# A change to a kernel

A Trainium2 kernel in raw Bass. Each change is traced through the code before it is run; then its result is given, and at the end why.

## The inputs

From the reference program:

~~~python
D_MODEL = 2048
BATCH = 1
SEQ = 256
DEPTH = 1
D_RNN = 2048
RNN_HEADS = 16
RNN_BLOCK = D_RNN // RNN_HEADS
CONV_WIDTH = 4
LRU_C = 8.0
MLA_HEADS = 16
Q_LORA = 512
KV_LORA = 512
QK_NOPE = 128
QK_ROPE = 64
V_HEAD = 128
ROPE_THETA = 10000.0
Q_BLOCK = 128
PEER_HEADS = 8
N_KEYS = 128
N_EXPERTS = N_KEYS * N_KEYS
D_KEY = 256
PEER_TOPK = 16
PEER_CHUNK = 128
DN_ALPHA = (2.0 * DEPTH) ** 0.25
DN_BETA = (8.0 * DEPTH) ** -0.25
LN_EPS = 1e-5
RMS_EPS = 1e-6
IN_WIDTHS = (D_RNN, D_RNN, Q_LORA, KV_LORA, QK_ROPE, D_MODEL, D_MODEL)
IN_COLS = sum(IN_WIDTHS)
IN_SPLITS = tuple(int(v) for v in np.cumsum(IN_WIDTHS)[:-1])
kernel_name = "hybrid_rglru_mla_peer_deepnorm_adaln"
~~~

The reference program's inputs, by name, type and shape:

~~~text
x: float32 [1, 256, 2048]
c: float32 [1, 2048]
positions: int32 [1, 256]
w_ada: float32 [1, 2048, 12288]
b_ada: float32 [1, 12288]
w_in: float32 [1, 2048, 9280]
conv_w: float32 [1, 4, 2048]
conv_b: float32 [1, 2048]
w_rg_a: float32 [1, 16, 128, 128]
b_rg_a: float32 [1, 2048]
w_rg_x: float32 [1, 16, 128, 128]
b_rg_x: float32 [1, 2048]
rg_lambda: float32 [1, 2048]
w_rnn_out: float32 [1, 2048, 2048]
q_norm_g: float32 [1, 512]
w_uq: float32 [1, 512, 3072]
kv_norm_g: float32 [1, 512]
w_ukv: float32 [1, 512, 4096]
w_mla_out: float32 [1, 2048, 2048]
w_o: float32 [1, 2048, 2048]
ln1_g: float32 [1, 2048]
ln1_b: float32 [1, 2048]
peer_wq: float32 [1, 2048, 2048]
peer_keys: float32 [1, 2, 128, 128]
peer_u: float32 [1, 16384, 2048]
peer_v: float32 [1, 16384, 2048]
ln2_g: float32 [1, 2048]
ln2_b: float32 [1, 2048]
~~~

## The kernel

This version passes the check below. Parts that the changes do not touch are left out, as marked.

~~~python
import math
from contextlib import ExitStack
import numpy as np
import concourse.bass as bass
from concourse import mybir
F32 = mybir.dt.float32
F32R = mybir.dt.float32r
U32 = mybir.dt.uint32
I32 = mybir.dt.int32
ALU = mybir.AluOpType
ACT = mybir.ActivationFunctionType
AX_X = mybir.AxisListType.X
P = 128
D = 2048
S = 256
NT = S // P
KT = D // P
HEADS = 16
RANK = 512
LT = RANK // P
NOPE, ROPE, VH = 128, 64, 128
CONV = 4
PH, NK, TOPK = 8, 128, 16
EXPERTS = PH * TOPK
ALPHA = 2.0 ** 0.25
LN_EPS, RMS_EPS = 1e-5, 1e-6
SM_SCALE = (NOPE + ROPE) ** -0.5
GELU_C, GELU_S = 0.044715, 2.0 * math.sqrt(2.0 / math.pi)
C_XR, C_GR, C_QC, C_KVC = 0, D, 2 * D, 2 * D + RANK
C_KR = C_KVC + RANK
C_GRNN = C_KR + ROPE
C_GMLA = C_GRNN + D
NORM_ROWS = ("ln1_g", "ln1_b", "ln2_b", "ln2_g")
UNIT = 2048
# ... lines 35 to 40 stand in the diff
FRONT, ARENA = 20480, 32520
K_ID, K_MASK, K_ROT, K_IOTA, K_INVF, K_ONES, K_END = 0, 128, 512, 640, 656, 657, 785
def constants():
    c = np.zeros((P, K_END), np.float32)
    c[:, K_ID:K_ID + P] = np.eye(P)
    tri = np.where(np.arange(P)[None, :] <= np.arange(P)[:, None], 0.0, -1e30)
    c[:, K_MASK:K_MASK + P] = tri
    c[:, K_MASK + 2 * P:K_MASK + 3 * P] = tri
    half = ROPE // 2
    for o in (0, ROPE):
        for m in range(half):
            c[o + m + half, K_ROT + o + m] = -1.0
            c[o + m, K_ROT + o + half + m] = 1.0
    c[:, K_IOTA:K_IOTA + TOPK] = np.arange(TOPK)
    freq = np.float32(10000.0) ** (-np.arange(0, ROPE, 2, dtype=np.float32) / np.float32(ROPE))
    c[:, K_INVF] = np.concatenate([freq] * 4)
    c[:, K_ONES:K_ONES + P] = 1.0
    return c
IN_COLS = [C_QC, C_KVC] + [c + 512 * g for g in range(4) for c in (C_XR, C_GR)]
IN_COLS += [C_GRNN + 512 * g for g in range(4)] + [C_GMLA + 512 * g for g in range(4)]
def unit_rows(w, cols, width=512):
    v = w.reshape(4, 4, P, w.shape[1])
    u = np.stack([v[:, :, :, c:c + width] for c in cols])
    return np.ascontiguousarray(u.transpose(0, 1, 3, 2, 4)).reshape(len(cols) * 4 * P, 4 * width)
def columns_of(*vectors):
    return np.ascontiguousarray(np.concatenate([np.reshape(v, (-1, P)) for v in vectors]).T)
def layouts(a):
    w_in, w_ada = a["w_in"][0], a["w_ada"][0]
    first = w_ada[:, :2 * D].reshape(2, RING, 2, P, 2, 4, 512).transpose(5, 0, 1, 3, 2, 4, 6)
    uq = a["w_uq"][0].reshape(LT, P, HEADS, NOPE + ROPE)
    ukv = a["w_ukv"][0].reshape(LT, P, HEADS, NOPE + VH)
    kr = w_in[:, C_KR:C_KR + ROPE].reshape(KT, P, ROPE).transpose(1, 0, 2)
# ... lines 73 to 79 stand in the diff
        "w_in_u": unit_rows(w_in, IN_COLS), "w_gr_u": unit_rows(w_in, (C_GR, C_GR + 256), 256),
        "w_kr": np.concatenate([kr, kr], axis=2).reshape(P, KT * 2 * ROPE),
        "w_uqr": uq[:, :, :, NOPE:].transpose(1, 0, 2, 3).reshape(P, LT * HEADS * ROPE),
        "w_uq_h": uq[:, :, :, :NOPE].transpose(2, 1, 0, 3).reshape(HEADS * P, LT * NOPE),
        "w_uk_h": ukv[:, :, :, :NOPE].transpose(2, 1, 0, 3).reshape(HEADS * P, LT * NOPE),
        "w_uv_p": ukv[:, :, :, NOPE:].reshape(LT, P, HEADS // 2, 2 * VH).transpose(2, 1, 0, 3).reshape(HEADS // 2 * P, LT * 2 * VH),
        "w_rg": gates.transpose(1, 0, 3, 2, 4).reshape(4 * 2 * P, 4 * P),
        "keysT": a["peer_keys"][0].transpose(2, 0, 1).reshape(P, 2 * NK),
    }
    for n in ("w_rnn_out", "w_mla_out", "w_o", "peer_wq"):
        out[n + "_u"] = unit_rows(a[n][0], wide)
    for n in ("ln1_g", "ln1_b", "ln2_g", "ln2_b", "peer_u", "peer_v"):
        out[n] = a[n]
    return {n: np.ascontiguousarray(v) for n, v in out.items()}
DOTS_STEPS, TOPK_STEPS = 12, 25
class Chain:
    def __init__(self, eng, sem):
        self.eng, self.sem, self.base, self.n = eng, sem, 0, 0
# ... lines 98 to 103 left out
    def enter(self, i, first, per):
        self.kept, self.per = self.base + self.n, per
        self.base, self.n = i * per + (self.kept - first * per), 0
# ... lines 107 to 109 left out
def build(nc, t, out):
    with ExitStack() as ctx:
        def sem(name):
            return ctx.enter_context(nc.semaphore(name))
        with nc.sbuf_tensor("front", [P, FRONT], F32) as front, nc.sbuf_tensor("arena", [P, ARENA], F32) as arena:
            pass
        split = {n: ctx.enter_context(nc.sbuf_tensor(f"split_{n}", [P, words], F32R)) for n, words in (
            ("ring", RING * UNIT), ("f0", 2 * D), ("between0", 2 * D), ("pada", 2 * D), ("ht", KT * S), ("w0", 4096), ("w1", 4096), ("between1", 2048),
            ("hg", KT * S), ("g0", KT * S), ("between2", KT * S), ("ot", KT * S))}
        ps = ctx.enter_context(nc.psum_tensor("ps", [P, 8, 512], F32))
        R_RING, R_MODS, R_PADA = 0, 8192, 16384
        R_HT, R_WORK, R_HG, R_G, R_OT, R_SM = 0, 4096, 14336, 18432, 26624, 30720
        def at(off, n):
            return arena[:, off:off + n]
# ... lines 124 to 132 left out
        ring = [infront(R_RING + UNIT * s, UNIT) for s in range(RING)]
        ring3 = [r.rearrange("p (t c) -> p t c", t=4) for r in ring]
        mods = [infront(R_MODS + D * i, D) for i in range(4)]
        pada = [infront(R_PADA + D * i, D) for i in range(2)]
        hT = at3(R_HT, KT, S)
        acc = at(R_G + KT * S, 2 * D).rearrange("p (j h c) -> p j h c", j=4, h=2)
        early_flat = [at(R_HG, D), at(R_HG + D, D), mods[0], pada[0], pada[1], mods[1]]
        early_w = [p.rearrange("p (t c) -> p t c", t=4) for p in early_flat]
# ... lines 141 to 143 left out
        ones = cst[:, K_ONES:K_ONES + P]
# ... lines 145 to 151 left out
        cact = at(small(16), 16)
# ... lines 153 to 172 left out
        W = R_WORK
        qcT, kvT = at3(W, LT, S), at3(W + 1024, LT, S)
        cosT, sinT, krT = (at(W + o, S) for o in (2048, 2304, 2560))
        qkn = [at(W + 2816 + 2 * S * i, 2 * S) for i in range(2)]
        uqr = at3(R_G, LT, HEADS * ROPE)
        o_qr, o_qrs = R_G + 4096, R_G + 6144
        vv = [at3(R_OT + S * h, NT, VH) for h in range(HEADS)]
        sc = at(W + 4352, 384)
        pT = at3(W + 4736, 3, P)
        sq2 = [at3(W + 5120, LT, S), at3(W + 6144, LT, S)]
        rs2 = [at(W + 7168, S), at(W + 7424, S)]
        pt = [at(W + 7680 + S * i, S) for i in range(5)]
        krraw = at(W + 8960, S)
        rt = at(W + 9600, S)
        uq_flat = [at(W + 5120 + 512 * b, LT * NOPE) for b in range(2)]
        uk_flat = [at(W + 6144 + 512 * b, LT * NOPE) for b in range(2)]
        uv_flat = at(W + 7168, LT * 2 * VH)
        uq = [w.rearrange("p (k c) -> p k c", k=LT) for w in uq_flat]
        uk = [w.rearrange("p (k c) -> p k c", k=LT) for w in uk_flat]
# ... lines 192 to 197 stand in the diff
        o_acc2 = R_MODS + 4096
        ada_raw2 = [at(W + 1024 * i, 1024) for i in range(4)]
        XR, GR = R_MODS + 4096, R_MODS + 5120
        XC, RR, II, TP = (R_PADA + 1024 * i for i in range(4))
        GT = W + 8192
        wg_flat = [at(R_G + 3072 + 512 * k, 512) for k in range(2)]
        wg = at(R_G + 3072, 1024).rearrange("p (g h c) -> p g h c", g=2, h=4)
        def quad(off, j):
            return infront(off + S * j, S)
        x1 = [at(W + D * i, D) for i in range(NT)]
        h2 = [at(W + 2 * D + D * i, D) for i in range(NT)]
        keysT = at3(W + 8448, 2, P)
        stage, cand, onehot = at(W + 9216, 2 * NK), at3(W + 9472, TOPK, TOPK), at3(W + 9728, 2 * TOPK, TOPK)
        tk = [R_SM + 2 + K_MASK]
        def tk_at(n):
# ... lines 213 to 218 left out
        wo_t = [at(R_OT + 1024 * b, 1024) for b in range(2)]
        S_HT, S_HG, S_OT, S_MIX = (
            (split[h][:, :], split[l][:, :], off) for h, l, off in (
                ("f0", "ht", R_HT), ("w1", "hg", R_HG), ("ht", "ot", R_OT), ("w1", "g0", R_G)))
# ... lines 223 to 229 left out
        whi = [split["pada"][:, UNIT * i:UNIT * (i + 1)] for i in range(2)]
        wlo = [split["ring"][:, UNIT * i:UNIT * (i + 1)] for i in range(RING)]
        reused = [pada[1], mods[0], at(R_G, D), at(R_G + D, D)]
        wslot = ring + [pada[0]] + reused + [at(R_G + 3 * D, D), mods[3]] + reused + [pada[0]]
# ... lines 234 to 237 left out
        ln2 = [at(R_G + 2 * D, D), at(R_OT, D)]
        ln_t = at(R_OT + D, D)
        norm_rows = arena[0:4, R_G + 2 * D:R_G + 3 * D]
        zeros = colA
        zeros4 = zeros.unsqueeze(1).to_broadcast([P, 4, P])
        qT = [at3(R_G + KT * S + 1024 * i, 4, S) for i in range(2)]
        uslot = [at(R_HG, D), at(R_HG + D, D), mods[1], mods[2]] + ring
        vslot = [at(R_G + 3 * D, D)] + reused + [pada[0], at(R_HT, D), at(R_HT + D, D)]
        first_u = (0, 1, 2, 3, 4, 5, 6, 7, 0, 1, 2, 3, 4, 5, 6, 7)
        diag = [at(W + 8192 + P * i, P) for i in range(8)]
        in_cst, in_par, in_pos, in_xT, in_kr = (sem(n) for n in ("in_cst", "in_par", "in_pos", "in_xT", "in_kr"))
        in_ring = [sem(f"in_ring{i}") for i in range(RING)]
        in_head = [sem(f"in_head{i}") for i in range(2)]
        in_wg, in_x2, in_ln1, in_rows, in_keys = (sem(n) for n in ("in_wg", "in_x2", "in_ln1", "in_rows", "in_keys"))
        rows_need, rows_ok, ln2_rows_ok = (sem(n) for n in ("rows_need", "rows_ok", "ln2_rows_ok"))
        in_ln_cols = sem("in_ln_cols")
        in_wq = {u: sem(f"in_wq{u}") for u in (4, 5, 6, 7, 8, 9, 10, 15)}
        half_done, score0_done, half_ok, h2T1_out = (sem(n) for n in ("half_done", "score0_done", "half_ok", "h2T1_out"))
        in_early = [sem(f"in_early{i}") for i in range(6)]
        in_uv = sem("in_uv")
        halves_used = sem("halves_used")
        in_ada = [sem(f"in_ada{i}") for i in range(3)]
        in_ada2 = [sem(f"in_ada2_{i}") for i in range(4)]
        mod_used, col_ok = sem("mod_used"), sem("col_ok")
        in_u = [sem(f"in_u{i}") for i in range(8)]
        in_v = [sem(f"in_v{i}") for i in range(8)]
        dve_s, act_s, pool_s = sem("dve_self"), sem("act_self"), sem("pool_self")
        rope_ok = sem("rope_ok")
        pool_gate, dve_gate = sem("pool_gate"), sem("dve_gate")
        ada_used = sem("ada_used")
        sigc_ok, y_need, y_ok = (sem(n) for n in ("sigc_ok", "y_need", "y_ok"))
        r_ok, sin_ok = sem("angles_ok"), sem("sin_ok")
        acc_ok, modc_done, hT_ok = (sem(n) for n in ("acc_ok", "modc_done", "hT_ok"))
        unit_used, out_act, out_dve = (sem(n) for n in ("unit_used", "out_act", "out_dve"))
        kr_done, kr_out, krot_done, kr_ok = (sem(n) for n in ("kr_done", "kr_out", "krot_done", "kr_ok"))
        sq_ok, ssq_done, std_ok, lat_ok = (sem(n) for n in ("sq_ok", "ssq_done", "std_ok", "lat_ok"))
        in_uqr, q_done, q_out, q_rot, q_rotout = (sem(n) for n in ("in_uqr", "q_done", "q_out", "q_rot", "q_rotout"))
        h_qk, h_qkout, h_v, h_vout = (sem(f"h_{n}") for n in ("qk", "qkout", "v", "vout"))
        h_s, h_neg, h_exp, h_p, h_t, h_tout, h_o, h_oout = (sem(f"h_{n}") for n in ("s", "neg", "exp", "p", "t", "tout", "o", "oout"))
        xc_ok, gates_done, gates_out, tanh_ok, sqrt_ok, gelu_in, gelu_ok, hg_ok, in_gate_ok = (sem(n) for n in (
            "xc_ok", "gates_done", "gates_out", "tanh_ok", "sqrt_ok", "gelu_in", "gelu_ok", "hg_ok", "in_gate_ok"))
        mod_done, mod_ok, mix_ok, mix_t, mix_hi = (sem(n) for n in ("mod_done", "mod_ok", "mix_ok", "mix_t", "mix_hi"))
        var_ok, std1_ok, h2T_done, h2T_out = (sem(n) for n in ("var_ok", "std1_ok", "h2T_done", "h2T_out"))
        sc_done, sc_out, stage_ok, best_ok, gexp_ok, topk_ok, zero_ok = (sem(n) for n in (
            "sc_done", "sc_out", "stage_ok", "best_ok", "gexp_ok", "topk_ok", "zero_ok"))
        shift_ok, norm_ok, norm1_ok = sem("shift_ok"), sem("norm_ok"), sem("norm1_ok")
        decay_ok = sem("decay_ok")
        whi_ok, wlo_ok, shi_ok, slo_ok = (sem(n) for n in ("whi_ok", "wlo_ok", "shi_ok", "slo_ok"))
        dots_done, z_ok, a_ok, diag_ok, pv_done, y_done = (sem(n) for n in ("dots_done", "z_ok", "a_ok", "diag_ok", "pv_done", "y_done"))
        ln2_ok, in_out = sem("ln2_ok"), sem("in_out")
        ada_v = t["w_ada"][0].rearrange("(t p) c -> p t c", p=P)
        block = ctx.enter_context(nc.Block())
        def psblock(b):
            return ps[:, 2 * (b % 2):2 * (b % 2) + 2, :]
# ... lines 292 to 327 stand in the diff
                b = h % 2
                sp.dma_start(uq_flat[b], t["w_uq_h"][h * P:(h + 1) * P, :]).then_inc(in_head[b], 16)
                sp.dma_start(uk_flat[b], t["w_uk_h"][h * P:(h + 1) * P, :]).then_inc(in_head[b], 16)
            def value_weights(m):
                sp.dma_start(uv_flat, t["w_uv_p"][m * P:(m + 1) * P, :]).then_inc(in_uv, 16)
            def gate_weights(g):
                for k in range(2):
                    sp.dma_start(wg_flat[k], t["w_rg"][(2 * g + k) * P:(2 * g + k + 1) * P, :]).then_inc(in_wg, 16)
            def unit_load(b, s):
                sp.wait_ge(unit_used, 4 * b + s - 3)
                sp.dma_start(ring[s], input_unit(b, s)).then_inc(in_ring[s], 16)
            sp.wait_ge(lat_ok, 2)
            for h in range(2):
                head_weights(h)
            value_weights(0)
            for s in range(RING):
                unit_load(B_XR + 2, s)
# ... lines 345 to 347 left out
            for h in range(HEADS):
# ... lines 349 to 353 left out
                b = B_XR + 3 + h // 2
# ... lines 355 to 359 left out
            for b in range(B_XR + 3 + HEADS // 2, B_RNN):
                for s in range(RING):
                    unit_load(b, s)
            with sp.Fori(0, 4) as g:
                units("w_rnn_out_u", g, g + B_RNN)
            sp.dma_start(at(W + 8448, 2 * NK), t["keysT"]).then_inc(in_keys, 16)
            with sp.Fori(0, 2) as g:
                units("w_mla_out_u", g, g + B_MLA)
            sp.wait_ge(mod_used, 8 * KT)
            sp.dma_start(at3(W, NT, D), t["x"][0].rearrange("(t p) c -> p t c", p=P)).then_inc(in_x2, 16)
            sp.dma_start(ln_cols, t["ln1_c"]).then_inc(in_ln_cols, 16)
            with sp.Fori(2, 4) as g:
                units("w_mla_out_u", g, g + B_MLA)
            sp.wait_ge(unit_used, 4 * (B_RNN + 4))
            for i, n in enumerate(("ln1_g", "ln1_b")):
                sp.dma_start(ln1[i], bass.AP(t[n].tensor, t[n].offset, [[0, P], [1, D]])).then_inc(in_ln1, 16)
            with sp.Fori(0, 4) as g:
                units("w_o_u", g, g + B_O)
            def query_weights(u, landed):
# ... lines 379 to 385 stand in the diff
                query_weights(s, in_ring[s])
            for u in (4, 5, 7, 8):
                query_weights(u, in_wq[u])
            sp.wait_ge(out_dve, 14)
            query_weights(6, in_wq[6])
            sp.wait_ge(unit_used, 4 * B_WQ + 5)
            query_weights(15, in_wq[15])
            for s in range(RING):
                sp.wait_ge(unit_used, 4 * B_WQ + s + 6)
                query_weights(11 + s, in_wq[5 + s])
            sp.wait_ge(sc_done, 4)
            for i, n in enumerate(NORM_ROWS):
                sp.dma_start(norm_rows[i:i + 1, :], t[n]).then_inc(in_rows, 16)
            for T in range(NT):
# ... lines 400 to 404 left out
        def _(pool):
# ... lines 406 to 417 left out
            with pool.Fori(0, 4) as n:
# ... lines 419 to 432 left out
            def index_group(ix, H, e):
                pool.sem_inc(pool_gate, 1)
                me.do(pool.tensor_copy(ix[:, e % 8:e % 8 + GROUP], arena[:, bass.ds(H * TOPK + (o_idx + e), GROUP)].bitcast(U32)))
                me.wait()
                pool.sem_inc(pool_gate, 1)
# ... lines 438 to 467 left out
            with pool.Fori(1, last - 2) as H:
# ... lines 469 to 502 left out
        def _(pe):
            def mm(o, l, r, start, stop, **k):
                return pe.matmul(o, l, r, start=start, stop=stop, skip_group_check=True, **k)
            pe.wait_ge(in_cst, 16)
            def unit(b, s):
                o = psblock(b).rearrange("p b (h c) -> p (b h) c", h=2)
                pe.wait_ge(in_ring[s], 16 * (b + SLOT_BASE))
                w = ring[s][:, 0:1024].rearrange("p (t c) -> p t c", t=4)
                for k in range(4):
                    kt = 4 * s + k
                    for m in (2, 3):
                        last = mm(o[:, m, :], w[:, k, (m - 2) * P:(m - 1) * P], hT[:, kt, :], kt == 0 and m % 2 == 0, kt == KT - 1)
                last.then_inc(unit_used, 1)
            def early_half(j):
                pe.wait_ge(in_head[j % 2], 16 * (j // 2 + 1))
                for k in range(4):
                    kt = 4 * j + k
                    for m in range(2):
# ... lines 521 to 531 stand in the diff
                i = 3 * (j % 2) + c
                pe.wait_ge(in_early[i], 16 * (j // 2 + 1))
                for k in range(4):
                    kt = 4 * j + k
# ... lines 536 to 541 stand in the diff
                for c in range(3 if j < 3 else 2):
                    early_unit(j, c)
                pe.wait_ge(in_kr, 16)
                for kt in range(4 * j, 4 * j + 4):
                    last = mm(ps[:, 4, 0:S], krw[:, kt, :], hT[:, kt, :], False, kt == KT - 1)
                if j < 3:
                    ada_columns(j + 1)
                    early_half(j)
            last.then_inc(kr_done, 1)
            early_unit(3, 2)
            early_half(3)
            pe.wait_ge(kr_out, 1)
            mm(ps[:, 4, 0:S], cst[:, K_ROT:K_ROT + P], krraw, True, True).then_inc(krot_done, 1)
            for i in range(2):
                pe.wait_ge(sq_ok, i + 1)
                for k in range(LT):
                    last = mm(ps[:, 6 + i, 0:S], ones, sq2[i][:, k, :], k == 0, k == LT - 1)
                last.then_inc(ssq_done, 1)
            pe.wait_ge(out_act, B_XR)
            unit(B_XR + 1, 0)
# ... lines 562 to 564 left out
            for g in range(4):
                if g == 1:
                    pe.wait_ge(std_ok, 2)
                for a in range(2):
                    for k in range(LT):
                        last = mm(ps[:, 4 + g, a * S:(a + 1) * S], uqr[:, k, (2 * g + a) * P:(2 * g + a + 1) * P], qcT[:, k, :], k == 0, k == LT - 1)
                last.then_inc(q_done, 1)
            unit(B_XR + 1, 1)
            for g in range(4):
                pe.wait_ge(q_out, g + 1)
                mm(ps[:, 4 + g, :], cst[:, K_ROT:K_ROT + P], at(o_qr + 512 * g, 512), True, True).then_inc(q_rot, 1)
            unit(B_XR + 1, 2)
            unit(B_XR + 1, 3)
            pe.wait_ge(q_rotout, 4)
            pe.wait_ge(lat_ok, 2)
            def queries(h):
                b = h % 2
                pe.wait_ge(in_head[b], 32 * (h // 2 + 2))
                if h and h % 4 == 0:
                    pe.wait_ge(col_ok, h // 4)
                for k in range(LT):
                    mm(ps[:, 4, 0:S], uq[b][:, k, 0:NOPE], qcT[:, k, :], k == 0, k == LT - 1)
                for k in range(LT):
                    last = mm(ps[:, 4, S:2 * S], uk[b][:, k, :], kvT[:, k, :], k == 0, k == LT - 1)
# ... lines 589 to 596 left out
                for k in range(LT):
                    last = mm(ps[:, 7, 0:2 * VH], kvT[:, k, T * P:(T + 1) * P], uv[:, k, :], k == 0, k == LT - 1)
# ... lines 599 to 606 left out
            def scores_of(h):
# ... lines 608 to 613 left out
                half = slice(h % 2 * ROPE, (h % 2 + 1) * ROPE)
                qro = at(o_qr + S * (h // 2), S)
                for T in range(NT):
                    o = ps[:, 5, T * P:(2 * T + 1) * P]
                    n = (T + 1) * P
                    mm(o, qn[:, T * P:(T + 1) * P], kn[:, 0:n], True, False)
                    last = mm(o, qro[half, T * P:(T + 1) * P], krT[half, 0:n], False, True)
                last.then_inc(h_s, 1)
            def values(h):
                pe.wait_ge(h_tout, h + 1)
                pe.wait_ge(h_vout, min(h + 2, HEADS))
                mm(ps[:, 7, S:S + P], vv[h][:, 0, :], pT[:, 0, :], True, True)
                mm(ps[:, 7, S + P:2 * S], vv[h][:, 0, :], pT[:, 1, :], True, False)
                mm(ps[:, 7, S + P:2 * S], vv[h][:, 1, :], pT[:, 2, :], False, True).then_inc(h_o, 1)
            def gate(g, k):
                if k == 0:
                    pe.wait_ge(in_wg, 32 * (g + 1))
                    pe.wait_ge(xc_ok, g + 1)
                    pe.wait_ge(out_act, 2 * g + B_XR + 2)
                else:
                    pe.wait_ge(gates_out, 2 * g + 1)
                for m in range(4):
                    last = mm(ps[:, 2 + m // 2, (m % 2) * S:(m % 2 + 1) * S], wg[:, k, m, :], quad(XC, m), True, True)
                last.then_inc(gates_done, 1)
            def mod_columns(src, part):
                for k in range(8):
                    last = mm(ps[:, 4, 8 * part + k:8 * part + k + 1], src[:, k * P:(k + 1) * P], ones[:, 0:1], True, True)
                last.then_inc(modc_done, 1)
            def head_unit(b, s):
# ... lines 643 to 649 left out
                for k in range(4):
                    kt = 4 * s + k
                    for m in range(0 if b >= B_G else 4):
                        cols = slice(m * P, (m + 1) * P)
                        mm(o[:, m, :], wh[k // 2][:, k % 2, cols], hi[:, kt, :], kt == 0 and m % 2 == 0, False)
                        mm(o[:, m, :], wh[k // 2][:, k % 2, cols], lo[:, kt, :], False, False)
                        last = mm(o[:, m, :], wl[:, k, cols], hi[:, kt, :], False, kt == KT - 1)
                    for T in range(NT if b >= B_G else 0):
                        rows, ot = slice(T * P, (T + 1) * P), psblock(b)[:, T, :]
                        mm(ot, hi[:, kt, rows], wh[k // 2][:, k % 2, :], kt == 0, False)
                        mm(ot, hi[:, kt, rows], wl[:, k, :], False, False)
                        last = mm(ot, lo[:, kt, rows], wh[k // 2][:, k % 2, :], False, kt == KT - 1)
                last.then_inc(unit_used, 1)
            for h in range(HEADS):
                g, n = h // 4, h % 4
                b, s = B_XR + 2 + h // 2, 2 * (h % 2)
# ... lines 666 to 689 left out
            def split_blocks(b0, src, evac, ready, first=0, rounds=2, between=None, behind=None):
                hi, lo = by_tile(src[0]), by_tile(src[1])
                with pe.Fori(first, rounds) as g:
                    for k2 in range(2):
# ... lines 694 to 697 left out
                        for s in range(RING):
# ... lines 699 to 702 left out
                            for k in range(4):
                                kt = 4 * s + k
                                start, end = kt == 0, kt == KT - 1
                                for T in range(NT):
                                    rows = slice(T * P, (T + 1) * P)
                                    mm(o[:, T, :], hi[:, kt, rows], wh[:, k, :], start, False)
                                    mm(o[:, T, :], hi[:, kt, rows], wl[:, k, :], False, False)
                                    last = mm(o[:, T, :], lo[:, kt, rows], wh[:, k, :], False, end)
# ... lines 711 to 713 left out
            def modulation(ch):
# ... lines 715 to 717 left out
                for kt in range(KT):
                    last = mm(ps[:, 4 + kt // 4, kt % 4 * P:(kt % 4 + 1) * P],
# ... lines 720 to 725 left out
            def branch_blocks(first, rounds, between=None):
                split_blocks(B_G2, S_HT, lambda g, k: pe.wait_ge(out_act, g * 2 + (B_G2 + k - 1)),
                             first=first, rounds=rounds, between=between, ready=lambda s: pe.wait_ge(slo_ok, s + 1))
            def attended_blocks(first, rounds, behind):
                split_blocks(B_MLA, S_OT, lambda g, k: pe.wait_ge(out_dve, g * 2 + (5 + k)),
                             first=first, rounds=rounds, ready=lambda s: pe.wait_ge(slo_ok, 12), behind=behind)
            def output_blocks(first, rounds, behind=None):
                split_blocks(B_O, S_MIX, lambda g, k: pe.wait_ge(out_dve, g * 2 + (9 + k)),
                             first=first, rounds=rounds, ready=lambda s: pe.wait_ge(slo_ok, 12 + s + 1), behind=behind)
# ... lines 735 to 780 left out
            def query_unit(u, half=(0, 1, 2, 3), depth=(0, 1, 2, 3)):
                b, s = B_WQ + u // RING, u % RING
# ... lines 783 to 787 left out
                else:
                    pe.wait_ge(in_ring[s], 16 * (B_WQ + SLOT_BASE))
                for k in depth:
                    kt = 4 * s + k
                    for m in half:
                        last = mm(o[:, m, :], wslot3[u][:, k, m * P:(m + 1) * P], hT[:, kt, :], kt == 0 and m % 2 == 0, kt == KT - 1)
                return last
            def query_half(s, T):
                pe.wait_ge(h2T_out if T == 0 else h2T1_out, s + 1)
                for k in range(4):
                    kt = 4 * s + k
                    for m in range(2):
                        last = mm(ps[:, 0, m * S + T * P:m * S + (T + 1) * P], wslot3[s][:, k, m * P:(m + 1) * P], hT[:, kt, T * P:(T + 1) * P],
                                  kt == 0 and m == 0, kt == KT - 1)
                return last
            def scores(b):
# ... lines 804 to 808 left out
                for T in range(NT):
                    for q in range(4):
                        last = mm(ps[:, 4 + 2 * k + T, q * P:(q + 1) * P], qT[k][:, q, T * P:(T + 1) * P], keysT[:, q % 2, :], True, True)
# ... lines 812 to 815 left out
            for s in range(RING):
                pe.wait_ge(*((in_ring[s], 16 * (B_WQ + SLOT_BASE))))
# ... lines 818 to 822 left out
            for q in range(2):
                last = mm(ps[:, 2, q * P:(q + 1) * P], qT[0][:, q, 0:P], keysT[:, q, :], True, True)
# ... lines 825 to 827 left out
            for s in range(RING):
# ... lines 829 to 831 left out
            for s in range(1, RING):
                query_unit(s, (2, 3)).then_inc(unit_used, 1)
            for b in range(1, 4):
                pe.wait_ge(*((stage_ok, 1) if b == 1 else (out_act, B_RNN + b)))
                for s in range(RING):
                    query_unit(RING * b + s).then_inc(unit_used, 1)
# ... lines 838 to 840 left out
            pe.sem_inc(pv_done, 2 * GROUP)
            def products(H, T, count=TOPK, end=False):
                for e in range(count):
# ... lines 844 to 846 left out
                    for j in range(4):
                        last = mm(ps[:, 4 * T + j, :], diag[q], vslot[q][:, j * 512:(j + 1) * 512], False, end and e == TOPK - 1)
                    last.then_inc(pv_done, 1)
            def last_products(H, T, count):
                pe.wait_ge(diag_ok, H * TOPK + TOPK)
                for e in range(TOPK - count, TOPK):
                    pe.wait_ge(in_v[e % 8], H * 32 + 32)
                for j in range(4):
                    for e in range(TOPK - count, TOPK):
                        last = mm(ps[:, 4 * T + j, :], diag[e % 8], vslot[e % 8][:, j * 512:(j + 1) * 512], False, e == TOPK - 1)
                    last.then_inc(y_done, 1)
            def row_broadcast(n):
                pe.wait_ge(in_rows, 64)
                pe.wait_ge(*((ln2_rows_ok, 1) if n == 3 else (rows_need, n + 1)))
                for j in range(4):
                    last = mm(ps[:, j, :], ident[0:4, n:n + 1].to_broadcast([4, P]), norm_rows[:, j * 512:(j + 1) * 512], True, True)
                last.then_inc(rows_ok, 1)
            pe.wait_ge(zero_ok, 1)
            for T in range(NT):
                pe.wait_ge(*((out_act, B_RNN + 5) if T == 0 else (mod_ok, 4)))
                for j in range(4):
                    mm(ps[:, 4 * T + j, :], zeros, zeros4, True, False)
# ... lines 869 to 876 left out
                with pe.Fori(1 if T == 0 else PH + 4, (T + 1) * PH - 1) as H:
                    products(H, T)
                if T == 0:
                    products(PH - 1, T, end=True)
                    pe.wait_ge(pv_done, 2 * GROUP + EXPERTS)
                    pe.sem_inc(y_done, 4)
                else:
                    products(NT * PH - 1, T, count=TOPK - 2)
                    last_products(NT * PH - 1, T, 2)
        @block.scalar
        def _(act):
# ... lines 888 to 902 left out
            latent(B_QC, W, 6)
            latent(B_KVC, W + 1024, 2)
# ... lines 905 to 909 left out
            channels_out(B_XR, infront(XR, 1024))
            act.wait_ge(halves_used, 4)
# ... lines 912 to 920 left out
            def head_weight(i):
                b, s = B_SPLIT + i // RING, i % RING
                act.wait_ge(in_ring[s], 16 * (b + SLOT_BASE))
                if i == 0:
                    act.wait_ge(q_done, 4)
                else:
                    act.wait_ge(unit_used, 4 * b + s - 1 if i > 1 else 4 * B_XR + 5)
# ... lines 928 to 932 left out
                A(wh[0], ring[s][:, 0:1024], ACT.Copy)
                A(wh[1], ring[s][:, 1024:2048], ACT.Copy).then_inc(whi_ok, 1)
            head_weight(0)
            head_weight(1)
            act.wait_ge(unit_used, 4 * (B_XR + 2))
            A(infront(GR + 512, 512), ps[:, 3, :], ACT.Copy).then_inc(out_act, 1)
            def output(h):
                act.wait_ge(h_o, h + 1)
                A(at(R_OT + S * h, S), ps[:, 7, S:2 * S], ACT.Copy).then_inc(h_oout, 1)
            def probabilities(h):
# ... lines 943 to 945 left out
                A(at(W + 4736, 3 * P), ps[:, 6, 0:3 * P], ACT.Copy).then_inc(h_tout, 1)
            def gate_out(g, k):
# ... lines 948 to 951 left out
                act.sem_inc(gates_out, 1)
# ... lines 953 to 971 left out
            for h in range(HEADS):
                g, n = h // 4, h % 4
                b = B_XR + 2 + h // 2
# ... lines 975 to 981 left out
                A(at3(R_OT + S * (h - h % 2), 2, S)[:, :, h % 2 * VH:(h % 2 + 1) * VH], ps[:, 7, 0:2 * VH].rearrange("p (a c) -> p a c", a=2), ACT.Copy).then_inc(h_vout, 1)
# ... lines 983 to 1005 left out
            def weight(g, b, s):
                act.wait_ge(in_ring[s], g * 32 + 16 * (b + SLOT_BASE))
                act.wait_ge(unit_used, g * 8 + (4 * b + s - 1))
                A(whi[s % 2], ring[s], ACT.Copy).then_inc(whi_ok, 1)
            def weights(b0, evac=None, first=0, rounds=2, behind=None):
                with act.Fori(first, rounds) as g:
# ... lines 1012 to 1055 left out
            weights(B_MLA, first=1, rounds=2, behind=behind_second)
            weights(B_O, rounds=1, behind=behind_output)
            for u in (2, 3, 4, 5, 6, 7):
                weight(0, B_O + 2 + u // RING, u % RING)
# ... lines 1060 to 1072 left out
            def stage_scores(H, ahead):
                A(stage, arena[:, bass.ds(H * (2 * NK) + (R_OT + ahead * 2 * NK), 2 * NK)], ACT.Copy).then_inc(stage_ok, 1)
# ... lines 1075 to 1083 left out
            def scores_out(b):
                act.wait_ge(sc_done, b + 1)
                for T in range(NT):
                    A(at(R_OT + D * T + 512 * b, 512), ps[:, 4 + 2 * (b % 2) + T, :], ACT.Copy).then_inc(sc_out, 1)
# ... lines 1088 to 1101 left out
            act.sem_inc(sc_out, 4)
# ... lines 1103 to 1116 left out
            act.sem_inc(a_ok, 2)
# ... lines 1118 to 1145 left out
            def loop(first, end):
                with act.Fori(first, end) as H:
                    me.enter(H, first, TOPK // GROUP)
# ... lines 1149 to 1156 left out
                me.leave(end - first)
# ... lines 1158 to 1194 left out
        def _(dve):
# ... lines 1196 to 1204 left out
            me.do(TT(cact, colB[:, 0:16], sigc, ALU.mult))
            me.wait()
            def softplus():
                me.do(TS(lt[3], lam_c, -1.0, None, ALU.mult))
                me.wait()
                me.do(TT(lt[0], lt[3], lam_c, ALU.max))
                me.wait()
                dve.sem_inc(y_need, 1)
                dve.wait_ge(y_ok, 1)
                me.do(TS(lt[2], lt[1], 2.0, None, ALU.add))
                me.wait()
                me.do(V.reciprocal(lt[2], lt[2]))
                me.wait()
                me.do(TT(lt[1], lt[1], lt[2], ALU.mult))
                me.wait()
                me.do(TT(lt[2], lt[1], lt[1], ALU.mult))
                me.wait()
                me.do(TS(lt[4], lt[2], 1.0 / 19.0, None, ALU.mult))
                me.wait()
                for k in range(17, 2, -2):
                    me.do(STT(lt[4], lt[4], 1.0 / k, lt[2], ALU.add, ALU.mult))
                    me.wait()
                me.do(STT(lt[4], lt[4], 1.0, lt[1], ALU.add, ALU.mult))
                me.do(TS(lt[3], lt[3], 0.0, 4.0, ALU.max, ALU.mult))
                me.wait()
                me.do(STT(sp4, lt[4], 8.0, lt[3], ALU.mult, ALU.add))
                me.wait()
                me.do(TS(sigc, sp4, -2.0, None, ALU.mult))
                me.wait()
            def angles():
# ... lines 1235 to 1243 left out
                me.wait()
                c1 = 6.28125
                c2 = float(np.float32(np.round((2.0 * math.pi - c1) * 2.0 ** 21) / 2.0 ** 21))
                c3 = 2.0 * math.pi - c1 - c2
                src = pt[1]
                for c in (c1, c2, c3):
                    me.do(STT(pt[2], pt[3], -c, src, ALU.mult, ALU.add))
                    me.wait()
                    src = pt[2]
                me.do(TS(pt[2], pt[2], 3.1415925, -3.1415925, ALU.min, ALU.max))
                me.wait()
                dve.sem_inc(r_ok, 1)
            def sines():
                dve.wait_ge(sin_ok, 2)
                me.do(V.tensor_copy(sinT, pt[3]))
# ... lines 1259 to 1288 stand in the diff
                    sines()
            for i, lat in enumerate((qcT, kvT)):
                dve.wait_ge(out_act, i + 1)
                TT(sq2[i], lat, lat, ALU.mult).then_inc(sq_ok, 1)
            dve.wait_ge(krot_done, 1)
            me.wait()
            me.do(TT(rt, krraw, cosT, ALU.mult))
            me.do(TT(krT, ps[:, 4, 0:S], sinT, ALU.mult))
            me.wait()
            TT(krT, krT, rt, ALU.add).then_inc(kr_ok, 1)
            for i, lat in enumerate((qcT, kvT)):
                dve.wait_ge(std_ok, i + 1)
                me.do(V.reciprocal(rs2[i], rs2[i]))
                me.wait()
                for k in range(LT):
# ... lines 1304 to 1330 left out
            dve.sem_inc(rope_ok, 1)
            def convolve(g):
                dve.wait_ge(out_act, 2 * g + B_XR + 1)
# ... lines 1334 to 1343 left out
                dve.sem_inc(xc_ok, 1)
            gt = at(GT, 1024)
            ii, tp, xc = (infront(o, 1024) for o in (II, TP, XC))
            def gelu_argument(g):
                dve.wait_ge(out_act, 2 * g + B_XR + 2)
# ... lines 1349 to 1364 left out
            def scan(g):
# ... lines 1366 to 1368 left out
                me.wait()
                for m in range(4):
                    me.do(V.tensor_tensor_scan(quad(XC, m), at(R_HG + 1024 * g + S * m, S), quad(II, m), 0.0, ALU.mult, ALU.add))
                me.wait()
                me.do(TT(qq, xc, gt, ALU.mult))
                me.wait()
                dve.sem_inc(hg_ok, 1)
            def modulate(g, first, last):
                for kt in range(first, last):
                    i = KT * g + kt
                    dve.wait_ge(in_ada[i % 3], 16 * (i // 3 + 1))
                    if kt:
                        dve.wait_ge(mod_used, i)
                        STT(ada_acc, ada_raw[i % 3], cact[:, kt:kt + 1], ada_acc, ALU.mult, ALU.add).then_inc(mod_used, 1)
# ... lines 1383 to 1389 stand in the diff
                o, w = (0, 4096) if j is None else (1024 * j, 1024)
                dve.wait_ge(shi_ok, n)
                TT(src[1][:, o:o + w], at(src[2] + o, w), src[0][:, o:o + w].bitcast(F32), ALU.subtract).then_inc(slo_ok, 4 if j is None else 1)
            def low_channels(j):
                dve.wait_ge(unit_used, 4 * (B_XR + 1) + j + 1)
                low(S_HT, 1, j)
            def head_weight(i):
                s, wh = i % RING, head_high(i)
                dve.wait_ge(whi_ok, i + 1)
                for j in range(2):
                    part = slice(1024 * j, 1024 * (j + 1))
                    last = TT(wlo[s][:, part], ring[s][:, part], wh[j].bitcast(F32), ALU.subtract)
                last.then_inc(wlo_ok, 1)
            def weight(g, b, s):
                dve.wait_ge(whi_ok, g * 8 + (4 * (b - B_SPLIT) + s + 1))
                TT(wlo[s], ring[s], whi[s % 2].bitcast(F32), ALU.subtract).then_inc(wlo_ok, 1)
            def first_weight(s):
                dve.wait_ge(in_ring[s], 16 * (B_G2 + SLOT_BASE))
                V.tensor_copy(whi[s], ring[s]).then_inc(whi_ok, 1)
# ... lines 1409 to 1477 left out
            def weights(b0, evac, more=None, rounds=2, extra=None):
                with dve.Fori(0, rounds) as g:
# ... lines 1480 to 1482 left out
            def chunk_rows(g, i):
                part = front[:, bass.ds(g * 1024 + o_acc2, 1024)]
                for kt in (2 * i, 2 * i + 1):
                    dve.wait_ge(in_ada2[kt % 4], g * 64 + 16 * (kt // 4 + 1))
                    if kt:
                        dve.wait_ge(mod_used, g * KT + (4 * KT + kt))
                        STT(part, ada_raw2[kt % 4], cact[:, kt:kt + 1], part, ALU.mult, ALU.add).then_inc(mod_used, 1)
                    else:
                        TS(part, ada_raw2[0], cact[:, 0:1], None, ALU.mult).then_inc(mod_used, 1)
            last_part = infront(o_acc2 + 3 * 1024, 1024)
            def last_rows(g, i):
                dve.wait_ge(in_ada2[i % 4], g * 32 + (3 * 64 + 16 * (i // 4 + 1)))
                dve.wait_ge(mod_used, g * 8 + (7 * KT + i))
                STT(last_part, ada_raw2[i % 4], cact[:, bass.ds(g * 8 + i, 1)], last_part, ALU.mult, ALU.add).then_inc(mod_used, 1)
            evac_steps = {B_G2: 0, B_RNN: 1, B_MLA: 2, B_O: 6}
            dve.sem_inc(out_dve, 2)
# ... lines 1499 to 1506 left out
            def gated(j, g, b):
# ... lines 1508 to 1511 left out
                dve.sem_inc(out_dve, 1)
            def mixed(g, b):
# ... lines 1514 to 1516 left out
                dve.sem_inc(mix_ok, 1)
# ... lines 1518 to 1530 left out
            def gated_out(g, b):
# ... lines 1532 to 1537 left out
                dve.sem_inc(out_dve, 1)
            def residual(g, b):
                k = b % 2
                for T in range(NT):
                    xs = arena[:, bass.ds(g * 1024 + (W + D * T + 512 * k), 512)]
                    me.do(STT(xs, xs, ALPHA, wo_t[k][:, T * 512:(T + 1) * 512], ALU.mult, ALU.add))
                me.wait()
                for T in range(NT):
                    me.do(V.bn_stats(arena[:, bass.ds(g * 12 + (o_bn[T] + 6 * k), 6)], arena[:, bass.ds(g * 1024 + (W + D * T + 512 * k), 512)]))
# ... lines 1547 to 1593 left out
            dve.sem_inc(out_dve, 1)
# ... lines 1595 to 1614 left out
            def hold():
                me.wait()
                dve.sem_inc(dve_gate, 1)
# ... lines 1618 to 1632 left out
            def top_halves(H):
                dve.wait_ge(stage_ok, H + 1)
                dve.sem_inc(dve_gate, 1)
# ... lines 1636 to 1676 left out
            dve.sem_inc(dots_done, 2 * GROUP)
# ... lines 1678 to 1687 left out
            for e in range(TOPK):
# ... lines 1689 to 1691 left out
                dve.wait_ge(in_u[s], 16 * (first_u[:e + 1].count(s)))
# ... lines 1693 to 1728 left out
            def sums_read():
# ... lines 1730 to 1733 left out
                dve.sem_inc(rows_need, 1)
            def norm_row(n, op):
# ... lines 1736 to 1739 left out
                dve.sem_inc(rows_need, 1)
# ... lines 1741 to 1748 left out
            def loop(first, end, T):
                with dve.Fori(first, end) as H:
                    me.enter(H, first, DOTS_STEPS + TOPK_STEPS)
                    dots(H, T, True)
                me.leave(end - first)
# ... lines 1754 to 1785 left out
~~~

## The check

Each version is built for the chip and then run in the instruction-level simulator with its race detector on. The run must end, and the outputs must be finite and agree with the reference within bounds. A version can fail by a data race, a semaphore race, a deadlock, NaN or inf, wrong values, a read of memory that it has not written, or a refusal by the build. The simulator fills memory that was never written with NaN and refuses most reads of bytes that still belong to an earlier tile. The race detector takes semaphore waits and drains, with what follows from them, as order. Queue order serves between TensorE's matmuls and transposes, except in the row-tile case below; on another engine it does not order a compute instruction's write after an earlier compute instruction's read, whatever the distance. It also counts as data races, when nothing orders them, two engines on one PSUM bank and 32-partition quadrant, reads included; two matmuls from different row tiles of one tiling mode into one bank and quadrant; and two Pool instructions in which different Q7 cores both read or both write the same 16 partitions, the cores being counted from each operand's start partition. A wait on an engine's compute instruction covers its earlier compute instructions. Most reads of SBUF or PSUM bytes last written under another tensor's name are refused, padding included.

## Change 1, to the kernel above

~~~diff
--- before.py
+++ after.py
@@ -35,6 +35,8 @@
 RING = 4
 B_QC, B_KVC, B_XR, B_G, B_G2, B_RNN, B_MLA, B_O, B_WQ, B_END = 0, 1, 2, 10, 12, 18, 22, 26, 30, 34
 ADA_UNITS = 2 * KT
+PE_ADA = (1, 4, 7, 10, 13, 15)
+DVE_ADA = tuple(kt for kt in range(KT) if kt not in PE_ADA)
 SLOT_BASE = ADA_UNITS // RING - B_XR
 B_SPLIT = B_XR + 2
 GROUP = 4
@@ -73,7 +75,7 @@
     gates = np.stack([a[n][0].reshape(4, 4, P, P) for n in ("w_rg_a", "w_rg_x")])
     wide = range(0, D, 512)
     out = {
-        "x": a["x"], "xT": a["x"][0].T.reshape(KT, P, S).transpose(1, 0, 2).reshape(P, KT * S),
+        "x": a["x"], "xT": a["x"][0].T.reshape(4, 4, P, S).transpose(0, 2, 1, 3).reshape(4 * P, 4 * S),
         "par": columns_of(a["conv_w"], a["conv_b"], a["b_rg_a"], a["b_rg_x"], a["rg_lambda"], a["c"], a["q_norm_g"], a["kv_norm_g"], a["b_ada"]),
         "ln1_c": columns_of(a["ln1_g"], a["ln1_b"]), "positions": a["positions"], "w_ada": a["w_ada"],
         "ada_first": first.reshape(ADA_UNITS * P, UNIT),
@@ -192,6 +194,7 @@
         uv = uv_flat.rearrange("p (k c) -> p k c", k=LT)
         krw = at3(R_OT, KT, 2 * ROPE)
         half_flat = [infront(R_MODS + 3 * D + 1024 * i, 1024) for i in range(2)]
+        first_ada = ring + early_flat[3:] + [at(W + 5120, UNIT)]
         half_w = [w.rearrange("p (t c) -> p t c", t=4) for w in half_flat]
         ada_acc = at(W + 9216, 1024)
         ada_raw = [at(o, 1024) for o in (R_G + 6144, R_G + 7168, R_G + 2048)]
@@ -292,36 +295,45 @@
         @block.sync
         def _(sp):
             sp.dma_start(at(o_par, P + 24 + 6 * KT), t["par"]).then_inc(in_par, 16)
-            def ada(j, i, first):
+            def ada(j, i):
                 for s in range(RING):
-                    if not first:
-                        sp.wait_ge(ada_used, i * 8 + (16 * j + 2 * (s - 3)))
+                    sp.wait_ge(ada_used, i * 8 + (16 * j + 2 * (s - 3) - len(PE_ADA)))
                     sp.dma_start(ring[s], t["ada_first"][bass.ds(i * (RING * P) + (8 * j + s) * P, P), :]).then_inc(in_ring[s], 16)
+            def x_chunk(j):
+                sp.dma_start(at(R_HT + 1024 * j, 1024), t["xT"][j * P:(j + 1) * P, :]).then_inc(in_xT, 16)
+            def first_half(j):
+                if j >= 2:
+                    sp.wait_ge(halves_used, j - 1)
+                sp.dma_start(half_flat[j % 2], half_unit(0, j)).then_inc(in_head[j % 2], 16)
             def input_unit(b, s):
                 return t["w_in_u"][(4 * b + s) * P:(4 * b + s + 1) * P, :]
             def half_unit(h, s):
                 return t["w_gr_u"][(4 * h + s) * P:(4 * h + s + 1) * P, :]
+            for u in range(2 * RING):
+                sp.dma_start(first_ada[u], t["ada_first"][u * P:(u + 1) * P, :]).then_inc(in_ring[u % RING], 16)
+                if u == 5:
+                    x_chunk(0)
             for j in range(4):
-                if j == 0:
-                    ada(0, 0, True)
-                    sp.dma_start(at(R_HT, KT * S), t["xT"]).then_inc(in_xT, 16)
-                with sp.Fori(1 if j == 0 else 0, 2) as i:
-                    ada(j, i, False)
+                if j == 1:
+                    sp.wait_ge(modc_done, len(PE_ADA))
+                if j:
+                    x_chunk(j)
+                    with sp.Fori(0, 2) as i:
+                        ada(j, i)
+                    if j == 1:
+                        sp.dma_start(at(R_OT, KT * 2 * ROPE), t["w_kr"]).then_inc(in_kr, 16)
+                    first_half(j - 1)
                 for c, b in enumerate((B_QC, B_KVC, B_XR)):
                     if j >= 2:
                         sp.wait_ge(unit_used, 3 * j - 5 + c)
                     sp.dma_start(early_flat[3 * (j % 2) + c], input_unit(b, j)).then_inc(in_early[3 * (j % 2) + c], 16)
-                if j >= 2:
-                    sp.wait_ge(halves_used, j - 1)
-                sp.dma_start(half_flat[j % 2], half_unit(0, j)).then_inc(in_head[j % 2], 16)
-                if j == 0:
-                    sp.dma_start(at(R_OT, KT * 2 * ROPE), t["w_kr"]).then_inc(in_kr, 16)
+            first_half(3)
             def units(w, g, b):
                 for s in range(RING):
                     sp.wait_ge(unit_used, b * RING + (s - 3))
                     sp.dma_start(ring[s], t[w][bass.ds(g * (RING * P) + s * P, P), :]).then_inc(in_ring[s], 16)
             sp.dma_start(at(R_G, LT * HEADS * ROPE), t["w_uqr"]).then_inc(in_uqr, 16)
-            sp.wait_ge(ada_used, 2 * ADA_UNITS)
+            sp.wait_ge(ada_used, 2 * ADA_UNITS - len(PE_ADA))
             for s in range(RING):
                 sp.dma_start(ring[s][:, 0:1024], half_unit(1, s)).then_inc(in_ring[s], 16)
             def head_weights(h):
@@ -379,7 +391,7 @@
                 sp.dma_start(wslot[u], t["peer_wq_u"][u * P:(u + 1) * P, :]).then_inc(landed, 16)
             sp.wait_ge(slo_ok, 16)
             query_weights(9, in_wq[9])
-            sp.wait_ge(modc_done, 12)
+            sp.wait_ge(modc_done, len(PE_ADA) + 12)
             query_weights(10, in_wq[10])
             for s in range(RING):
                 sp.wait_ge(unit_used, 4 * B_WQ + s - 3)
@@ -521,11 +533,19 @@
                         last = mm(ps[:, 5, m * S:(m + 1) * S], half_w[j % 2][:, k, m * P:(m + 1) * P], hT[:, kt, :], kt == 0 and m == 0, kt == KT - 1)
                 last.then_inc(halves_used, 1)
             def ada_columns(j):
-                pe.wait_ge(acc_ok, j + 1)
+                pe.wait_ge(acc_ok, j + 2)
                 for h in range(2):
                     for k in range(4):
                         o = S + 8 * j + 4 * h + k
-                        last = mm(ps[:, 4, o:o + 1], acc[:, j, h, k * P:(k + 1) * P], ones[:, 0:1], j == 0 and h == 0 and k == 0, True)
+                        last = mm(ps[:, 4, o:o + 1], acc[:, j, h, k * P:(k + 1) * P], ones[:, 0:1], False, True)
+                last.then_inc(modc_done, 1)
+            def first_columns(kt):
+                pe.wait_ge(in_ring[kt // 2 % RING], 16 * (kt // 8 + 1))
+                w = first_ada[kt // 2][:, kt % 2 * 1024:(kt % 2 + 1) * 1024].rearrange("p (h c) -> p h c", h=2)
+                for h in range(2):
+                    for k in range(4):
+                        o = S + 4 * h + k
+                        last = mm(ps[:, 4, o:o + 1], w[:, h, k * P:(k + 1) * P], cact[:, kt:kt + 1], kt == PE_ADA[0] and h == 0 and k == 0, False)
                 last.then_inc(modc_done, 1)
             def early_unit(j, c):
                 o = ps[:, (6, 2, 0)[c]:(6, 2, 0)[c] + 2, :].rearrange("p b (h c) -> p (b h) c", h=2)
@@ -536,6 +556,9 @@
                     for m in range(4):
                         last = mm(o[:, m, :], early_w[i][:, k, m * P:(m + 1) * P], hT[:, kt, :], kt == 0 and m % 2 == 0, kt == KT - 1)
                 last.then_inc(unit_used, 1)
+            pe.wait_ge(acc_ok, 1)
+            for kt in PE_ADA:
+                first_columns(kt)
             ada_columns(0)
             for j in range(4):
                 pe.wait_ge(hT_ok, 4 * j + 4)
@@ -1259,30 +1282,30 @@
                 me.do(TT(pt[4], pt[4], pt[4], ALU.mult))
                 me.wait()
                 me.do(TS(cosT, pt[4], -2.0, 1.0, ALU.mult, ALU.add))
+            dve.sem_inc(acc_ok, 1)
+            softplus()
             for j in range(4):
                 part = at(R_G + KT * S + 1024 * j, 1024)
-                for kt in range(KT):
+                mine = KT * j - len(PE_ADA) if j else 0
+                for n, kt in enumerate(range(KT) if j else DVE_ADA):
                     i, s = kt // 8, kt // 2 % RING
-                    if kt % 2 == 0:
-                        dve.wait_ge(in_ring[s], j * 32 + 16 * (i + 1))
-                    raw = ring[s][:, kt % 2 * 1024:(kt % 2 + 1) * 1024]
+                    dve.wait_ge(in_ring[s], j * 32 + 16 * (i + 1))
+                    raw = (ring[s] if j else first_ada[kt // 2])[:, kt % 2 * 1024:(kt % 2 + 1) * 1024]
                     if kt:
-                        dve.wait_ge(ada_used, j * KT + kt)
+                        dve.wait_ge(ada_used, mine + n)
                         STT(part, raw, cact[:, kt:kt + 1], part, ALU.mult, ALU.add).then_inc(ada_used, 1)
                     else:
                         TS(part, raw, cact[:, 0:1], None, ALU.mult).then_inc(ada_used, 1)
-                dve.wait_ge(ada_used, j * KT + KT)
+                dve.wait_ge(ada_used, KT * (j + 1) - len(PE_ADA))
                 dve.sem_inc(acc_ok, 1)
-                dve.wait_ge(modc_done, j + 1)
-                dve.wait_ge(in_xT, 16)
+                dve.wait_ge(modc_done, len(PE_ADA) + j + 1)
+                dve.wait_ge(in_xT, 16 * (j + 1))
                 me.do(TT(sh1, ps[:, 4, S + 8 * j:S + 8 * j + 4], modc[:, 4 * j:4 * j + 4], ALU.add))
                 me.do(TT(sc1, ps[:, 4, S + 8 * j + 4:S + 8 * j + 8], modc[:, KT + 4 * j:KT + 4 * j + 4], ALU.add))
                 me.wait()
                 for k in range(4):
                     h = at(R_HT + 1024 * j + S * k, S)
                     TS(h, h, sc1[:, k:k + 1], sh1[:, k:k + 1], ALU.mult, ALU.add).then_inc(hT_ok, 1)
-                if j == 0:
-                    softplus()
                 if j == 1:
                     angles()
                 if j == 2:
@@ -1383,7 +1406,7 @@
                     else:
                         TS(ada_acc, ada_raw[i % 3], cact[:, 0:1], None, ALU.mult).then_inc(mod_used, 1)
             def columns(n, count):
-                dve.wait_ge(modc_done, 4 + n + count)
+                dve.wait_ge(modc_done, len(PE_ADA) + 4 + n + count)
                 c = modc[:, 2 * KT + 8 * n:2 * KT + 8 * (n + count)]
                 TT(c, c, ps[:, 4, 0:8 * count], ALU.add).then_inc(col_ok, 1)
             def low(src, n, j=None):
~~~

### Trace

1. The hunks in order.
 - Constants: `PE_ADA` (6 tiles), `DVE_ADA` (10 tiles: 0,2,3,5,6,8,9,11,12,14).
 - Host layout: `xT` becomes four stacked chunks of [128, 1024].
 - `first_ada`: eight slots, ring 0-3, `pada[0]`, `pada[1]`, `mods[1]`, `at(W + 5120, 2048)`.
 - SP: eight unguarded unit loads on `in_ring[u % RING]`, chunked x loads on `in_xT`, moved half and `w_kr` loads, new `ada_used` and `modc_done` counts.
 - `modc_done` for query unit 10: +6.
 - PE: `ada_columns` waits `j + 2` and never starts; new `first_columns` into bank 4 columns S..S+7.
 - DVE: extra `acc_ok`, `softplus()` moved ahead, round 0 over `DVE_ADA`, per-chunk `in_xT` wait.
 - `columns`: `modc_done` +6.

2. Layouts. `first` is transposed to (j, i, s, p, two, half, 512), so unit u of j=0 sits in rows u*128 and holds tiles 2u, 2u+1, each 1024 words as (half, 512). `first_ada[kt // 2]` with `kt % 2 * 1024` selects the right tile. For `xT`, reshape(4,4,P,S) transposed (0,2,1,3) gives chunk j, partition p, four tiles of S: this is what `at(R_HT + 1024 * j, 1024)` needs. Both agree.

3. Slot space. `early_flat[3:]` is `pada[0], pada[1], mods[1]`, free until the j=1 early loads. Unit 7 covers W+5120..W+7167; `pt` begins at W+7680, and `sq2` and `uq_flat` come later. `half_flat` lies at `mods[3]`. No printed buffer that is live then overlaps. Where `lt`, used by the moved `softplus`, lies is on left-out lines.

4. Are slots overwritten too early? At j=1 SP waits `modc_done` 6, so all PE reads of the first units are finished. For i=0, `16*1 + 2*(s-3) - 6` gives 4, 6, 8, 10. DVE counts: after 4, tiles 0,2,3,5 are read, so ring 0 (tile 0) is free; 6 covers ring 1 (2,3); 8 covers ring 2 (5); 10 is the whole round. For i=1 the waits are 12, 14, 16, 18, against `mine` = 10 plus two per slot: exact. j=2, s=0 waits 20 = 10+10, tiles 8 and 9 of j=1: exact. The last wait, `2*ADA_UNITS - 6` = 58 = 10+3*16, is right. The early j=1 loads into `pada` and `mods[1]` come after the 18, so DVE is done there too.

5. PSUM arithmetic. The matmul for tile 1, first column, has start and clears bank 4's bits in all four quadrants; the seven other columns have bits clear and overwrite; tiles 4,7,10,13,15 add; `ada_columns(0)` adds the DVE partial sum. Columns S+8j for j=1..3 find clear bits and overwrite. The later `krw` group, with start False, also finds clear bits in columns 0:S. The Trainium skill states this add-or-overwrite rule. DVE reads bank 4 after `modc_done` 7+j, and PE returns to the bank only after `hT_ok` 4j+4. No collision, and the sum is right.

6. Who orders `cact` for PE? `me.wait()` follows its write, then `dve.sem_inc(acc_ok, 1)`; PE has `pe.wait_ge(acc_ok, 1)`. The later increments give 2..5, and `ada_columns(j)` waits j+2. `softplus` overwrites `sigc`, but `cact`'s read of it is already waited on. That closes.

7. Deadlock? SP issues eight units, x chunk 0 and the j=0 early loads with no wait; PE gives `modc_done` 6; DVE gives 10; SP's wait for 12 needs DVE past round 0, which needs `modc_done` 7 and x chunk 0, both available. `w_kr` comes after the j=1 units; PE's `in_kr` wait at j=0 precedes `ada_columns(1)`, while DVE's j=1 sums do not depend on it, so SP reaches it. At j=2 SP's 28..34 need DVE past j=1, which needs `ada_columns(1)`; available. `first_half(2)` needs `halves_used` 1, whose half was loaded at j=1. `first_half(3)` needs 2, and half 1 was loaded at j=2. The y exchange still precedes the angles. No cycle in printed lines.

8. Do the load semaphores still identify their load? Units 0 and 4 both do `.then_inc(in_ring[0], 16)`, with no wait between them in `for u in range(2 * RING)`. DVE waits `in_ring[0] >= 16` before reading tile 0 of unit 0, and PE waits the same for tile 1. Formerly every second load into a slot sat behind `sp.wait_ge(ada_used, ...)`, and the DVE instruction counted there had itself waited for the first 16. That chain is gone for i=1 of j=0. The same holds for pairs 1/5, 2/6 and 3/7.

9. Can queue order rescue it? The Trainium skill says that a DMA's 16 increments come from engines that finish independently, that completion is not FIFO per issuing engine, and that two in-flight DMAs sharing one semaphore let a wait for the first be filled by the second's early increments. It asks for one semaphore per in-flight slot. With eleven of unit 0's increments and five of unit 4's, the count is 16 while part of unit 0 is missing. So `in_ring[0] >= 16` can be met by different increments, and nothing printed separates them. As between these two loads, the waits for 32 are sound, since they need both.

10. `in_xT` has the same shape. Chunk 0 and chunk 1 share it; between them SP waits only `modc_done` 6, which tells of unit loads and PE, not of chunk 0. DVE waits `in_xT >= 16` only after `modc_done` 7, so chunk 1 may be in flight with chunk 0. Chunk 2 follows `ada_used` 18, which shows chunk 0 landed, not chunk 1. This is a second instance of the fault.

11. Other semaphores: `in_early` keeps its `unit_used` guard, and `in_head` keeps `halves_used` before `first_half(2)` and `first_half(3)`. Slots reach eight ada loads each, matching `SLOT_BASE` = 6. `columns` and unit 10 gain the six extra increments. These hold.

12. Weighing: values, counts and slot reuse hold. The fault is that two unguarded loads per `in_ring` semaphore are waited on at the intermediate value 16, the earliest such wait being on unit 0, and the two loads overlap at kernel start since SP issues them without any wait. A data race on the ring bytes follows from the same cause, but the ambiguous wait is the root. The forecast is a semaphore race at `in_ring`, with `in_xT` next.

Verdict before the run: it fails with a semaphore race (chance of passing: 12 in 100).

### Result

The version failed with a semaphore race.

~~~text
SemaphoreRace: PE (I-1717) waits for semaphore $105 in_ring0 >= 16, which can be met by SP (I-53) (incremented it to 16) and also by SP (I-57) (incremented it to 32): on hardware the wait may pass after either.
~~~

## Trying a fix

Step 8 found it: PE's in_ring0 wait for 16 is met by unit 0 (I-53) or unit 4 (I-57). SP must await each counted load before the next increment, including in_ring[0] at 32 before j=1, and step 10's in_xT chunks. Waits need no extra semaphores and keep totals.

~~~diff
--- before.py
+++ after.py
@@ -311,4 +311,6 @@
                 return t["w_gr_u"][(4 * h + s) * P:(4 * h + s + 1) * P, :]
             for u in range(2 * RING):
+                if u >= RING:
+                    sp.wait_ge(in_ring[u % RING], 16)
                 sp.dma_start(first_ada[u], t["ada_first"][u * P:(u + 1) * P, :]).then_inc(in_ring[u % RING], 16)
                 if u == 5:
@@ -317,5 +319,7 @@
                 if j == 1:
                     sp.wait_ge(modc_done, len(PE_ADA))
+                    sp.wait_ge(in_ring[0], 32)
                 if j:
+                    sp.wait_ge(in_xT, 16 * j)
                     x_chunk(j)
                     with sp.Fori(0, 2) as i:
~~~

Each later increment now follows the increments already counted. Unit 4 needs its own wait because PE reads neither tile 8 nor tile 9; PE's six tiles show units 5, 6 and 7 landed. SP waits only for loads it has issued, so no new cycle arises, and all totals stay. The remaining risk is the moved softplus, whose lt buffers and ScalarE partner stand on left-out lines. Chance of passing: 83 in 100.

The patched version passed the check.

The run confirms that the waits together satisfy the check; the patched version was not run on a chip. The wait for 16 before units 4 to 7 cures the fault but gives up eight loads in flight at once.

The other two waits were not needed: the order they ask for was already there. "Unit 4 needs its own wait" is false: PE's wait for unit 7, issued later, covers unit 4. It covers chunk 0 too, so `in_xT` needed no mending at chunk 1.

## Why change 1 failed

A wait that counts one load of a semaphore is ambiguous when the next increment is ordered neither after that wait nor after the increments it counted. The message gives the check's form of this rule. The Trainium skill's DMA page gives the mechanism: SDMA engines finish independently, so a later DMA's early +1s can complete the count. A chip would be harmed: tile 1 could be read from a partly loaded ring slot (not run).

Formerly the second load into a slot stood behind `sp.wait_ge(ada_used, ...)`.

The trace in hindsight. The forecast was right; step 8 decided it, and step 9 gives the chip mechanism.

Step 10 is false: `modc_done` 6 "tells of unit loads and PE, not of chunk 0". PE reaches 6 only after waiting for unit 7, which SP issues after `x_chunk(0)`. By the check's rule that wait covers chunk 0. On a chip the strongly ordered increments give the same where both 128-partition loads use all 16 engines. "shows chunk 0 landed, not chunk 1" falls too: `ada_used` 18 needs the j=1 ring loads issued after chunk 1. Step 12's "with `in_xT` next" falls with it.

Step 11's "Slots reach eight ada loads each" holds only of the `in_ring` semaphores: units 4 to 7 land outside the ring, so each slot gets seven loads while its semaphore counts eight, which is what `SLOT_BASE` = 6 needs.

Step 3 left `lt` to left-out lines; the patched version keeps the early `softplus()` and passes.

To carry over. When loads are hoisted out of a guarded loop, check for each semaphore whether a second load's increment is ordered after the wait that counts the first, or after the first load's increments; before calling it a race, look also for a wait on a later load of the same queue that covers the first.
